# A change to a kernel

A Trainium2 kernel in Tile. Each change is traced through the code before it is run; then its result is given, and at the end why.

## The inputs

From the reference program:

~~~python
D_MODEL = 1024
BATCH = 1
SEQ = 2048
DEPTH = 1
CHUNK = 64
D_MIX = D_MODEL
D_ATT = D_MIX // 2
N_ATT_HEADS = 8
ATT_HEAD_DIM = D_ATT // N_ATT_HEADS
LEFT_CHUNKS = 8
BAND = (LEFT_CHUNKS + 1) * CHUNK
REL_CLIP = 128
D_GLA_V = D_MIX - D_ATT
N_GLA_HEADS = 4
D_GLA_K = D_GLA_V // 2
GLA_HEAD_K = D_GLA_K // N_GLA_HEADS
GLA_HEAD_V = D_GLA_V // N_GLA_HEADS
GLA_LOW_RANK = 16
GLA_TAU = 16.0
D_PLE = 256
LN_EPS = 1e-5
RMS_EPS = 1e-6
DEEPNORM_ALPHA = (2.0 * DEPTH) ** 0.25
DEEPNORM_BETA = (8.0 * DEPTH) ** -0.25
D_IN_PROJ = 4 * D_ATT + 2 * D_GLA_K + 2 * D_GLA_V + GLA_LOW_RANK
kernel_name = "hymba_chunked_attn_gla_deepnorm"
_first_inputs = setup_inputs
_narrow_inputs = setup_inputs
~~~

The reference program's inputs, by name, type and shape:

~~~text
x: float32 [1, 2048, 1024]
p: float32 [1, 1, 2048, 256]
ln_in_g: float32 [1024]
ln_in_b: float32 [1024]
w_in: float32 [1, 1024, 3600]
w_gla_gate: float32 [1, 16, 256]
b_gla_gate: float32 [1, 256]
rel_bias: float32 [1, 8, 257]
gla_norm_g: float32 [1, 4, 128]
w_out: float32 [1, 1024, 1024]
w_ple: float32 [1, 256, 1024]
w_ple_gate: float32 [1, 1024, 1024]
b_ple_gate: float32 [1, 1024]
ln_g: float32 [1, 1024]
ln_b: float32 [1, 1024]
~~~

## The kernel

This version passes the check below. Parts that the changes do not touch are left out, as marked.

~~~python
import heapq
from contextlib import ExitStack
import numpy as np
import concourse.bacc as bacc
import concourse.bass as bass
import concourse.tile as tile
from concourse import mybir
from concourse._compat import with_exitstack
from concourse.bass_utils import run_bass_kernel_spmd
import concourse._compat as _compat
def _quiet(msg, *args, **kwargs):
    kwargs.pop("level", None)
_compat.warn_once_per_call_stack = _quiet
_compat.log.warn_once_per_call_stack = _quiet
try:
    bass.log.warn_once_per_call_stack = _quiet
except Exception:
    pass
F32 = mybir.dt.float32
F32R = mybir.dt.float32r
I32 = mybir.dt.int32
AF = mybir.ActivationFunctionType
OP = mybir.AluOpType
AX = mybir.AxisListType
NEG = -1e30
ALPHA = 2.0 ** 0.25
NU = 61
DELAY = 1
LN_EPS = 1e-5
RMS_EPS = 1e-6
TAU_INV = 1.0 / 16.0
QSCALE = 0.125
# ... lines 33 to 48 left out
):
    nc = tc.nc
    seq = x.shape[0]
    NSB = seq // 1024
    base = ctx.enter_context(tc.tile_pool(name="base", bufs=1))
    pool_w = ctx.enter_context(tc.tile_pool(name="pool_w", bufs=8))
    pool_r = ctx.enter_context(tc.tile_pool(name="pool_r", bufs=2))
    pool_u = ctx.enter_context(tc.tile_pool(name="pool_u", bufs=NU))
    pool_p = ctx.enter_context(tc.tile_pool(name="pool_p", bufs=5))
    pool_t = ctx.enter_context(tc.tile_pool(name="pool_t", bufs=4))
    small = ctx.enter_context(tc.tile_pool(name="small", bufs=4))
    dram = ctx.enter_context(tc.tile_pool(name="dram", bufs=1, space=bass.MemoryType.DRAM))
    pproj = ctx.enter_context(tc.tile_pool(name="pproj", bufs=2, space=bass.MemoryType.PSUM))
    ptp = ctx.enter_context(tc.tile_pool(name="ptp", bufs=1, space=bass.MemoryType.PSUM))
    def U(name, dt=F32):
        return pool_u.tile([128, 512], dt, name=name, tag="u")
# ... lines 65 to 68 left out
    def defer(n, fn, heap=pend):
        clock["n"] += 1
        heapq.heappush(heap, (clock["t"] + n, clock["n"], fn))
    def run_pend(limit, heap=pend):
        while heap and heap[0][0] <= limit:
            heapq.heappop(heap)[2]()
    def step(sd):
        try:
            w = next(sd["gen"])
            sd["due"] += (1 if w is None else w) * sd["scale"]
            sd["done"] += 1
            if sd["done"] == sd["limit"]:
                sd["over"] = True
        except StopIteration:
            sd["over"] = True
    def tick():
        clock["t"] += 1
        run_pend(clock["t"])
        run_pend(clock["t"], lazy)
        for sd in list(sides):
            while not sd["over"] and sd["due"] <= clock["t"]:
                step(sd)
    def set_side(gen, scale=1.0, delay=0.0, limit=None, carry=False):
        sides.append({"gen": gen, "scale": scale, "due": clock["t"] + 1 + delay, "done": 0,
                      "limit": limit, "over": False, "carry": carry})
    def end_sides(every=False):
        for sd in list(sides):
            while not sd["over"] and (every or not sd["carry"]):
                step(sd)
        sides[:] = [sd for sd in sides if not sd["over"]]
    def end_pend():
        run_pend(1 << 60)
# ... lines 101 to 103 left out
    ident = base.tile([128, 128], F32, name="ident")
    anti = base.tile([128, 128], F32, name="anti")
# ... lines 106 to 110 left out
    vecs = base.tile([128, 30], F32, name="vecs")
# ... lines 112 to 114 left out
    hbpg = base.tile([128, 8], F32, name="hbpg")
    nc.vector.tensor_scalar(hbpg, vecs[:, 16:24], 0.5, None, op0=OP.mult)
    nhalf = base.tile([128, 8], F32, name="nhalf")
    nc.vector.memset(nhalf, -0.5)
    state = [[base.tile([128, 128], F32, name=f"st{s}_{i}") for i in range(2)] for s in range(2)]
    for s in range(2):
        nc.vector.memset(state[s][0], 0.0)
    wgt = base.tile([128, 256], F32R, name="wgt")
    def copy_split(src, hi, lo, lo_eng):
        nc.vector.tensor_copy(hi, src)
        lo_eng.tensor_tensor(lo, src, hi.bitcast(F32), op=OP.subtract)
    def rstd_of(var, eps, n):
        v1 = small.tile([128, 4], F32, name="v1")
        nc.vector.tensor_scalar(v1[:, :n], var, eps, None, op0=OP.add)
        r = small.tile([128, 4], F32, name="rstd")
        nc.gpsimd.tensor_tensor(r[:, :n], v1[:, :n], nhalf[:, :n], op=OP.pow)
        return r
    def x_load(sb, g, blocks=range(4)):
        xs = []
        for b in blocks:
            t0 = sb * 1024 + g * 512 + b * 128
            xs.append([U("x"), U("x")])
            for hf in range(2):
                nc.sync.dma_start(xs[-1][hf], x[t0:t0 + 128, hf * 512:(hf + 1) * 512])
        return xs
    def pair_stat(sts):
        mv = small.tile([128, 2, 2], F32, name="bmv2")
        for b, st in enumerate(sts):
            nc.vector.bn_aggr(mv[:, b, :], st)
        return mv, rstd_of(mv[:, :, 1], LN_EPS, 2)
    def pair_nm(mv, r):
        nm = small.tile([128, 2], F32, name="nmr2")
        nc.vector.scalar_tensor_tensor(nm, mv[:, :, 0], -1.0, r[:, 0:2], op0=OP.mult, op1=OP.mult)
        return nm
    def x_stat(xs, blocks):
        sts = []
        for b in blocks:
            st = small.tile([128, 2, 6], F32, name="bst")
            for i, h in enumerate(xs[b]):
                nc.vector.bn_stats(st[:, i, :], h)
            sts.append(st)
            yield
        mr = pair_stat(sts)
        yield
        nm = pair_nm(*mr)
        yield mr[1], nm
    def x_half(t, r, nm, b, eng):
        if eng is nc.scalar:
            nc.scalar.activation(t, t, AF.Identity, bias=nm[:, b:b + 1], scale=r[:, b:b + 1])
        else:
            eng.tensor_scalar(t, t, r[:, b:b + 1], nm[:, b:b + 1], op0=OP.mult, op1=OP.add)
    def x_norm(xs, on_act=False):
        for b in range(4):
            st = small.tile([128, 2, 6], F32, name="bst")
            for i, h in enumerate(xs[b]):
                nc.vector.bn_stats(st[:, i, :], h)
            mv = small.tile([128, 2], F32, name="bmv")
# ... lines 172 to 174 left out
            if on_act:
                nm = small.tile([128, 1], F32, name="nmr")
# ... lines 177 to 183 left out
    def ln_T(g, xs, pst, blocks=range(4)):
        c0 = blocks[0] * 128
        c = slice(c0, c0 + 128 * len(blocks))
        for k in range(8):
            ps = pst()
            for b in blocks:
                nc.tensor.transpose(ps[:, b * 128:(b + 1) * 128],
                                    xs[b][k // 4][:, (k % 4) * 128:(k % 4 + 1) * 128], ident)
            t = U("t")
# ... lines 193 to 196 left out
            copy_split(t[:, c], hT_hi[k][g][:, c], hT_lo[k][g][:, c],
                       nc.vector if k % 2 or len(blocks) < 4 else nc.gpsimd)
            yield
    order = []
    wt = {}
    def w_tile(pool, dt, i, name, tag="w"):
        n = order[i].shape[1] * order[i].shape[2]
        return pool.tile([128, 1088], dt, name=name, tag=tag)[:, 0:n].rearrange(
            "p (k c) -> p k c", c=order[i].shape[2])
    def w_load(i, pool=pool_r, tag="r"):
        if i >= len(order) or i in wt:
            return
        wt[i] = w_tile(pool, F32, i, "wraw", tag)
        nc.sync.dma_start(wt[i], order[i])
    def w_split(i, part=None):
        if i not in wt or isinstance(wt[i], tuple) and len(wt[i]) == 2:
            return
        if part != "lo":
            raw = wt[i]
            hi = w_tile(pool_w, F32R, i, "whi")
            if part == "act":
                nc.scalar.activation(hi, raw, AF.Copy)
            else:
                nc.vector.tensor_copy(hi, raw)
            wt[i] = (raw, hi, None)
        if part in (None, "lo"):
            raw, hi, _ = wt[i]
            lo = w_tile(pool_w, F32R, i, "wlo")
            nc.gpsimd.tensor_tensor(lo, raw, hi.bitcast(F32), op=OP.subtract)
            wt[i] = (hi, lo)
    def w_next(i):
        w_split(i)
        w_load(i + 2)
    def w_done(i):
        del wt[i]
        defer(DELAY, lambda: w_next(i + 4), lazy)
    def gemm(i, ks, c0, rhs, evac, last, cols=slice(0, 512), ps=None, lo_last=False):
        w_split(i)
        hi, lo = wt[i]
        if ps is None:
            ps = pproj.tile([128, 512], F32, name="proj")
# ... lines 238 to 242 left out
        for k, l, m in sum(job, []):
            nc.tensor.matmul(ps[:, cols], lhsT=l[:, c0 + k, :], rhs=rhs(k)[m][:, cols],
                             start=(j == 0), stop=(j == n - 1))
            j += 1
# ... lines 247 to 250 left out
        if evac:
            defer(1, lambda: evac(ps))
    def h_rhs(g):
        return lambda k: (hT_hi[k][g], hT_lo[k][g])
    AQ, AK, AV, AG, GQ, GK, GV, GG = 0, 4, 8, 12, 16, 18, 20, 24
    for sb in range(NSB):
# ... lines 257 to 266 left out
    def take(n):
        c = cur[0]
        cur[0] += n
        return list(range(c, c + n))
    def load_rows():
        rows = []
        for i in range(2):
            for hf in range(2):
                t = pool_p.tile([128, 640], F32, name="rows", tag="p")
                nc.sync.dma_start(t[:, 0:512], bass.AP(
                    tensor=lnrow.tensor, offset=lnrow.offset + i * 1024 + hf * 512,
                    ap=[[0, 128], [1, 512]]))
                rows.append(t[:, 0:512])
        return rows
    def ln_store(sb, g, b, hf, y, rows, eng, mul=None):
        (mul or nc.vector).tensor_tensor(y, y, rows[hf], op=OP.mult)
        eng.tensor_tensor(y, y, rows[2 + hf], op=OP.add)
        ln_put(sb, g, b, hf, y)
    def ln_put(sb, g, b, hf, y):
        t0 = sb * 1024 + g * 512 + b * 128
        nc.sync.dma_start(out[t0:t0 + 128, hf * 512:(hf + 1) * 512], y)
    def ln_out(sb, g, rows, ys, pst):
        for b in range(4):
            st = small.tile([128, 2, 6], F32, name="bst")
            pss = []
            for hf in range(2):
                ps = pst()
                for k in range(4):
                    nc.tensor.transpose(ps[:, k * 128:(k + 1) * 128],
                                        ys[hf * 4 + k][:, b * 128:(b + 1) * 128], ident)
                nc.vector.bn_stats(st[:, hf, :], ps)
                pss.append(ps)
                yield
            mv = small.tile([128, 2], F32, name="bmv")
            nc.vector.bn_aggr(mv, st)
            nm = small.tile([128, 1], F32, name="nmu")
# ... lines 303 to 309 left out
            for hf in range(2):
                nc.vector.scalar_tensor_tensor(y[hf], y[hf], r[:, 0:1], rows[hf],
                                               op0=OP.mult, op1=OP.mult)
                nc.gpsimd.tensor_tensor(y[hf], y[hf], rows[2 + hf], op=OP.add)
                ln_put(sb, g, b, hf, y[hf])
            yield
    def ln_last(sb, g, rows, ys, pst):
        st = [small.tile([128, 8, 6], F32, name="bst8") for _ in range(4)]
        y = [[U("ysb"), U("ysb")] for _ in range(4)]
        pss = {}
        def part(b, ks, ps):
            c = lambda k: slice(k % 4 * 128, k % 4 * 128 + 128)
            for k in ks:
                nc.tensor.transpose(ps[:, c(k)], ys[k][:, b * 128:(b + 1) * 128], ident)
            for k in ks:
                nc.vector.bn_stats(st[b][:, k, :], ps[:, c(k)])
        sc = {}
        def scale(b0):
            mv, r = pair_stat(st[b0:b0 + 2])
            nm = pair_nm(mv, r)
            for b in range(2):
                sc[b0 + b] = mv[:, b, 0:1], r[:, b:b + 1], nm[:, b:b + 1]
        def fin(b, hf, eng, mul=None):
            src = pss[b] if hf else y[b][0]
            nc.scalar.activation(y[b][hf], src, AF.Identity, bias=sc[b][2], scale=sc[b][1])
            ln_store(sb, g, b, hf, y[b][hf], rows, eng, mul)
        def fin_v(b, hf):
            src = pss[b] if hf else y[b][0]
            t = y[b][hf]
            nc.vector.scalar_tensor_tensor(t, src, sc[b][0], rows[hf], op0=OP.subtract, op1=OP.mult)
            nc.vector.scalar_tensor_tensor(t, t, sc[b][1], rows[2 + hf], op0=OP.mult, op1=OP.add)
            ln_put(sb, g, b, hf, t)
        for b in range(4):
            ps = pst(0)
            part(b, range(4), ps)
            nc.scalar.activation(y[b][0], ps, AF.Copy)
            yield 3
        yield 2
# ... lines 348 to 356 left out
        yield 3
        fin(0, 1, nc.gpsimd)
        fin(0, 0, nc.gpsimd)
        yield 1
        for b in range(2, 4):
            pss[b] = pst(b - 2)
            part(b, range(4, 6), pss[b])
        fin(1, 0, nc.gpsimd, nc.gpsimd)
        yield 3.5
        fin(1, 1, nc.gpsimd)
        yield 2
        for b in range(2, 4):
# ... lines 369 to 373 left out
        for b in range(2, 4):
            fin_v(b, 1)
            fin(b, 0, nc.gpsimd)
    def silu_evac(ps, k, g, first):
        t = U("t")
        nc.scalar.activation(t, ps, AF.Tanh, scale=0.5)
        if first:
            mix[k][g] = U("mix")
            nc.vector.scalar_tensor_tensor(mix[k][g], t, 1.0, ps, op0=OP.add, op1=OP.mult)
        else:
            nc.vector.scalar_tensor_tensor(t, t, 1.0, ps, op0=OP.add, op1=OP.mult)
            nc.vector.scalar_tensor_tensor(mix[k][g], t, 0.5, mix[k][g], op0=OP.mult, op1=OP.mult)
    Fd = dram.tile([8, 128, 768], F32, name="relrows")
    khist = dram.tile([4, 2, 128, 512], F32, name="khist")
    vhist = dram.tile([4, 2, 128, 512], F32, name="vhist")
    def rel_load():
        ext = pool_t.tile([128, 6, 256], F32, name="ext", tag="t").rearrange("p a b -> p (a b)")[0:8, 0:768]
        nc.sync.dma_start(ext[:, 511:767], relr[:, 0:256])
        return ext
    def rel_rows(ext):
        nc.vector.memset(ext[:, 767:768], 0.0)
        nc.vector.tensor_copy(ext[:, 0:511], ext[:, 511:512].to_broadcast([8, 511]))
        nc.scalar.dma_start(Fd, ext[:, None, :].to_broadcast([8, 128, 768]))
    def gla_phase(sb):
        es = ExitStack()
        gps = es.enter_context(tc.tile_pool(name="glaps", bufs=1, space=bass.MemoryType.PSUM))
        glrT = [U("glrT", F32R), U("glrT", F32R)]
        for t in glrT:
            nc.gpsimd.memset(t.bitcast(F32), 0.0)
        antib = anti.bitcast(I32)[:, None, :].to_broadcast([128, 2, 128])
        att = []
        ps_tp = lambda: ptp.tile([128, 512], F32, name="tp")
        ps_kv = lambda: gps.tile([128, 512], F32, name="kvp")
        ins = {}
        def ev_q(u):
            def ev(ps):
                ins[u, "q"] = U("gq")
                nc.scalar.activation(ins[u, "q"], ps, AF.Copy, scale=QSCALE)
            return ev
        def ev_k(u):
            def ev(ps):
                ins[u, "k"] = U("gk")
                nc.scalar.activation(ins[u, "k"], ps, AF.Copy)
            return ev
        def gemm_v(i, u, b0, lo_last=False, last=False):
# ... lines 419 to 422 left out
            W = [wt[i + n] if nw > 256 else [t.rearrange("p (k a) c -> p k (a c)", a=2) for t in wt[i + n]]
# ... lines 424 to 429 left out
            for b in (b0, b0 + 1):
                if nw > 256 or b == b0:
                    ps = pproj.tile([128, 512], F32, name="proj")
                c0 = 0 if nw > 256 else b % 2 * 256
                job = [[(k, hT_hi, 0), (k, hT_lo, 0), (k, hT_hi, 1)] for k in range(8)]
                if lo_last:
                    job = [x[:2] for x in job] + [x[2:] for x in job]
                job = sum(job, [])
                for n, (k, h, m) in enumerate(job):
                    nc.tensor.matmul(ps[:, c0:c0 + nw], lhsT=h[k][g][:, b * 128:(b + 1) * 128],
                                     rhs=W[k // 4][m][:, k % 4, :], start=(n == 0), stop=(n == 23))
                    j += 1
                    if j % 8 == 0:
                        tick()
                if nw > 256:
                    defer(1, lambda ps=ps, b=b: ev_vg(ps, u, b))
            if last:
                w_done(i)
                w_done(i + 1)
            if nw == 256:
                v = ins[u, "v"][b0 // 2].rearrange("p b c -> p (b c)")
                defer(1, lambda: nc.scalar.activation(v, ps, AF.Copy))
        def ev_vg(ps, u, b):
            v, gl = ins[u, "v"][b // 2][:, b % 2, :], ins[u, "g"]
            nc.scalar.activation(v, ps[:, 0:256], AF.Copy)
            nc.scalar.activation(gl[:, b * 16:b * 16 + 16], ps[:, 256:272], AF.Copy)
            if b == 3:
                defer(3, lambda: ev_g(u % 2, gl))
        def ev_g(g, gl):
            p2 = ps_kv()
            for b in range(4):
                nc.tensor.transpose(p2[0:16, b * 128:(b + 1) * 128], gl[:, b * 16:b * 16 + 16], ident)
            hl = glrT[g]
            nc.scalar.activation(hl[0:16, :], p2[0:16, :], AF.Copy)
            nc.scalar.activation(hl[64:80, :], p2[0:16, :], AF.Copy)
            nc.vector.tensor_tensor(hl[32:48, :], p2[0:16, :], hl[0:16, :].bitcast(F32), op=OP.subtract)
        def state_split(s, i):
            for h in range(2):
                r, c = slice(64 * h, 64 * h + 64), slice(128 * h, 128 * h + 128)
                copy_split(state[s][i][r, :], sd[i][0][r, c], sd[i][1][r, c], nc.vector)
        def unit(s, g):
            u = 2 * s + g
            q, k = ins.pop((u, "q")), ins.pop((u, "k"))
            v = ins.pop((u, "v"))
            eL, en, L, qf, qn, kf, kd, qp = (U(n) for n in ("eL", "en", "L", "qf", "qn", "kf", "kd", "qp"))
            c8 = lambda t: t.rearrange("p (c t) -> p c t", t=64)
            c42 = lambda t: t.rearrange("p (b c t) -> p b c t", c=2, t=64)
            z = ps_kv()
            nc.tensor.matmul(z, lhsT=wgt[:, s * 128:(s + 1) * 128], rhs=glrT[g], start=True, stop=True)
            bg = bgate[:, s:s + 1]
            yield 1
            nc.scalar.activation(eL, z, AF.Abs, bias=bg)
            nc.scalar.activation(eL, eL, AF.Exp, scale=-1.0)
            vh = [U("gvh", F32R).rearrange("p (b c) -> p b c", c=256) for _ in range(2)]
            vl = [U("gvl", F32R).rearrange("p (b c) -> p b c", c=256) for _ in range(2)]
            for i in range(2):
                copy_split(v[i], vh[i], vl[i], nc.gpsimd)
            nc.vector.tensor_scalar(en, z, bg, 0.0, op0=OP.add, op1=OP.min)
            yield 2
            nc.scalar.activation(eL, eL, AF.Ln, bias=1.0)
            yield 2.2
            nc.vector.tensor_tensor(en, en, eL, op=OP.subtract)
            nc.vector.tensor_tensor_scan(L, mask, en, 0.0, OP.mult, OP.add)
            yield 1.5
            nc.scalar.activation(eL, L, AF.Exp, scale=TAU_INV)
            nc.scalar.activation(en, L, AF.Exp, scale=-TAU_INV)
            Le = c42(L)[:, :, :, 63]
            W = small.tile([128, 4, 2], F32, name="W")
            nc.vector.tensor_tensor(W[:, :, 0], Le[:, :, 0], Le[:, :, 1], op=OP.add)
            nc.vector.tensor_copy(W[:, :, 1], Le[:, :, 1])
            dA = small.tile([128, 4, 2], F32, name="dA")
            yield 1.2
            kn = pool_t.tile([128, 6, 256], F32, name="kn", tag="t").rearrange(
                "p a b -> p (a b)")[:, 0:768].rearrange("p (b a t) -> p b a t", b=4, a=3)
            nc.gpsimd.tensor_tensor(c42(kd), W[:, :, :, None].to_broadcast([128, 4, 2, 64]), c42(L),
                                    op=OP.subtract)
            nc.vector.tensor_tensor(kn[:, :, 1, :], Le[:, :, 0:1].to_broadcast([128, 4, 64]),
                                    c42(L)[:, :, 0, :], op=OP.subtract)
            nc.scalar.activation(dA[:, :, 0], W[:, :, 0], AF.Exp, scale=TAU_INV)
            nc.scalar.activation(dA[:, :, 1], Le[:, :, 0], AF.Exp, scale=TAU_INV)
            nc.vector.tensor_tensor(qf, q, eL, op=OP.mult)
            yield 1.5
            nc.scalar.activation(kn[:, :, 1, :], kn[:, :, 1, :], AF.Exp, scale=TAU_INV)
            nc.scalar.activation(kd, kd, AF.Exp, scale=TAU_INV)
            nc.vector.tensor_tensor(kn[:, :, 0:3:2, :], c42(k), c42(en), op=OP.mult)
            nc.gpsimd.tensor_tensor(qn, q, en, op=OP.mult)
            yield 1.5
            nc.vector.tensor_tensor(kn[:, :, 1, :], kn[:, :, 1, :], c42(k)[:, :, 0, :], op=OP.mult)
            nc.vector.tensor_tensor(kd, kd, k, op=OP.mult)
            nc.gpsimd.tensor_tensor(kf, k, eL, op=OP.mult)
            yield 1.5
            nc.vector.tensor_copy(c42(qp)[:, :, 0, :], c42(qf)[:, :, 0, :])
            nc.vector.tensor_tensor(c42(qp)[:, :, 1, :], c42(qf)[:, :, 1, :],
                                    dA[:, :, 1:2].to_broadcast([128, 4, 64]), op=OP.mult)
            qs = U("qsh", F32R), U("qsl", F32R)
            copy_split(qp, *qs, nc.gpsimd)
            if g == 0:
                state_split(s, 0)
            p2 = ps_kv()
            for b in range(4):
                nc.tensor.transpose(p2[:, b * 128:(b + 1) * 128], kd[:, b * 128:(b + 1) * 128], ident)
            kdT = U("kdTh", F32R), U("kdTl", F32R)
            nc.scalar.activation(kdT[0], p2, AF.Copy)
            nc.vector.tensor_tensor(kdT[1], p2, kdT[0].bitcast(F32), op=OP.subtract)
            yield 2
            def scores(bp):
                CN = [gps.tile([128, 4, 128], F32, name=f"CN{h}") for h in range(2)]
                for bb in range(2):
                    b = 2 * bp + bb
                    for a in range(2):
                        for h in range(2):
                            r = slice(64 * h, 64 * h + 64)
                            t0 = b * 128 + a * 64
                            nc.tensor.matmul(CN[h][:, bb, a * 64:a * 64 + 64],
                                             lhsT=kn[r, b, a:a + 2, :].rearrange("p a t -> p (a t)"),
                                             rhs=qf[r, t0:t0 + 64], start=True, stop=True)
                    for h in range(2):
                        r = slice(64 * h, 64 * h + 64)
                        nc.tensor.matmul(CN[h][:, 2 + bb, :], lhsT=kf[r, b * 128:(b + 1) * 128],
                                         rhs=qn[r, b * 128:(b + 1) * 128], start=True, stop=True)
                for h in range(2):
                    A = att[bp][:, h]
                    nc.scalar.activation(A[0:64], CN[h][0:64, 0:2], AF.Copy)
                    nc.scalar.activation(A[64:128, :, 64:128], CN[h][64:128, 0:2, 64:128], AF.Copy)
                    nc.vector.copy_predicated(A, antib, CN[h][:, 2:4])
            def mid(bp):
                for bb in range(2):
                    b = 2 * bp + bb
                    so, sn = state[s][b % 2], state[s][(b + 1) % 2]
                    kvp = ps_kv()[:, 0:256]
                    for m, (i, w) in enumerate(((0, vh), (0, vl), (1, vh))):
                        nc.tensor.matmul(kvp, lhsT=kdT[i][:, b * 128:(b + 1) * 128], rhs=w[bp][:, bb, :],
                                         start=(m == 0), stop=(m == 2))
                    sh, sl = sd[b % 2]
                    for m, (i, w) in enumerate(((0, sh), (0, sl), (1, sh))):
                        nc.tensor.matmul(O[bp][:, 2 * bb:2 * bb + 2, :].rearrange("p h d -> p (h d)"),
                                         lhsT=qs[i][:, b * 128:(b + 1) * 128], rhs=w, start=(m == 0), stop=False)
                    for h in range(2):
                        nc.tensor.matmul(O[bp][:, 2 * bb + h, :], lhsT=att[bp][:, h, bb, :],
                                         rhs=v[bp][:, bb, h * 128:(h + 1) * 128], start=False, stop=(h == 1))
                    for h in range(2):
                        r = slice(64 * h, 64 * h + 64)
                        nc.vector.scalar_tensor_tensor(sn[r, :], so[r, :], dA[r, b, 0:1],
                                                       kvp[r, h * 128:(h + 1) * 128], op0=OP.mult, op1=OP.add)
                    if g == 0 or b < 3:
                        state_split(s, (b + 1) % 2)
                    yield
            scores(0)
            yield 1.5
            scores(1)
            yield 1.5
            O = [gps.tile([128, 4, 128], F32, name=f"O{h}") for h in range(2)]
            for bp in range(2):
                yield from mid(bp)
            set_side(tail(s, g, O), carry=True)
        def tail(s, g, O):
            sq = [U(f"sq{h}").rearrange("p (b d) -> p b d", b=4) for h in range(2)]
            for h in range(2):
                nc.scalar.activation(sq[h], O[h], AF.Square)
            yield 2
            rs = []
            for h in range(2):
                ss = small.tile([128, 4], F32, name="ss")
                nc.vector.tensor_reduce(ss, sq[h], axis=AX.X, op=OP.add)
                nc.vector.tensor_scalar(ss, ss, 1.0 / 128.0, None, op0=OP.mult)
                rs.append(rstd_of(ss, RMS_EPS, 4))
            yield 3
            for h in range(2):
# ... lines 598 to 600 left out
            for h in range(2):
                p2 = gps.tile([128, 4, 128], F32, name=f"O{h}").rearrange("p a b -> p (a b)")
                for b in range(4):
                    nc.tensor.transpose(p2[:, b * 128:(b + 1) * 128], sq[b // 2][:, b % 2 * 2 + h, :], ident)
                mix[4 + 2 * s + h][g] = U("mix")
                nc.scalar.activation(mix[4 + 2 * s + h][g], p2, AF.Copy,
                                     scale=gnorm[:, 2 * s + h:2 * s + h + 1])
                yield 2
# ... lines 609 to 611 left out
        def four(idx, s, g):
            u = 2 * s + g
            for b0 in (0, 2):
                gemm_v(idx[0], u, b0, last=(g == 1 and b0 == 2))
            gemm(idx[2], 8, 0, h_rhs(g), ev_q(u), g == 1)
            gemm(idx[3], 8, 0, h_rhs(g), ev_k(u), g == 1)
        def head(idx):
            names = ("O0", "O1", "tp")
            n = [0]
            def bank():
                n[0] += 1
                m = names[n[0] % 3]
                return ps_tp() if m == "tp" else gps.tile([128, 4, 128], F32, name=m).rearrange(
                    "p a b -> p (a b)")
            pss = [gps.tile([128, 4, 128], F32, name=f"CN{i}").rearrange("p a b -> p (a b)")
                    for i in range(2)]
            lo, hi = slice(0, 256), slice(256, 512)
            E = mybir.EngineType
            xs = edge["x0"]
            def side():
# ... lines 632 to 641 left out
                for r in (0, 32, 64):
                    r = slice(r, r + 16)
                    nc.vector.tensor_copy(wgt[r, :], wgr[r, :])
                nc.vector.tensor_tensor(wgt[r, :], wgr[r, :], wgt[r, :].bitcast(F32), op=OP.subtract)
# ... lines 646 to 648 left out
            with tc.manual_schedule(engines={E.DVE, E.Activation, E.Pool}):
# ... lines 650 to 654 left out
                w_split(0, "lo")
                for hf, b, eng in ((0, 0, nc.scalar), (0, 1, nc.vector), (1, 0, nc.vector), (1, 1, nc.scalar)):
                    x_half(xs[b][hf], *v, b, eng)
                w_split(1, "act")
                w_split(1, "lo")
                for _ in ln_T(0, xs, bank, range(0, 2)):
                    pass
                w_split(2, "act")
                w_split(2, "lo")
                for v in x_stat(xs, (2, 3)):
                    pass
                w_split(3, "act")
                for hf, b, eng in ((0, 0, nc.scalar), (0, 1, nc.vector), (1, 0, nc.vector), (1, 1, nc.scalar)):
                    x_half(xs[2 + b][hf], *v, b, eng)
                w_split(3, "lo")
                w_load(4)
                w_load(5)
                set_side(side(), delay=8, scale=0.9)
                gemm_v(idx[0], 0, 0, True)
                for m in (2, 3):
                    gemm(idx[m], 8, 0, h_rhs(0), None, False, lo, pss[m - 2], True)
                gemm_v(idx[0], 0, 2)
                for m in (2, 3):
                    gemm(idx[m], 8, 0, h_rhs(0), (ev_q, ev_k)[m - 2](0), False, hi, pss[m - 2])
                end_sides()
                end_pend()
        turn = [0]
        def ps_any():
            turn[0] += 1
            return gps.tile([128, 4, 128], F32, name=("CN0", "CN1", "O0", "O1")[turn[0] % 4]).rearrange(
                "p a b -> p (a b)")
        yield ps_any
        if sb:
            four(a, 0, 0)
        else:
            head(a)
        mask = U("smask")
        nc.gpsimd.memset(mask, 1.0)
        nc.gpsimd.memset(mask.rearrange("p (c t) -> p c t", t=64)[:, :, 0:1], 0.0)
        sd = []
        for i in range(2):
            t = U("sd", F32R)
            nc.gpsimd.memset(t.bitcast(F32), 0.0)
            sd.append((t[:, 0:256], t[:, 256:512]))
            t = U(f"att{i}")
            nc.gpsimd.memset(t, 0.0)
            att.append(t.rearrange("p (h b t) -> p h b t", h=2, b=2))
        end_sides()
        end_pend()
        set_side(unit(0, 0))
        four(a, 0, 1)
        end_sides()
        end_pend()
        set_side(unit(0, 1))
        four(b4, 1, 0)
        end_sides()
        end_pend()
        set_side(unit(1, 0))
        four(b4, 1, 1)
        end_sides()
        end_pend()
        set_side(unit(1, 1))
        for n in range(2):
            for g in range(2):
                gemm(gg[n], 8, 0, h_rhs(g),
                     lambda ps, n=n, g=g: silu_evac(ps, 4 + n, g, False), g == 1)
        end_sides()
        end_pend()
        def close():
            end_sides(True)
            es.close()
        edge["close"] = close
    def attn_phase(sb):
        es = ExitStack()
        aps = None
        Q = {}
        K = {}
        V = {}
        def ev_q(pr, g):
            def ev(ps):
                qh = [U("qh", F32R), U("qh", F32R)]
                ql = [U("ql", F32R), U("ql", F32R)]
                for h in range(2):
                    r = slice(64 * h, 64 * h + 64)
                    for d in (h, 1 - h):
                        o = slice(64 * d, 64 * d + 64)
                        nc.scalar.activation(qh[h][o, :], ps[r, :], AF.Copy, scale=QSCALE)
                    for d in (h, 1 - h):
                        o = slice(64 * d, 64 * d + 64)
                        nc.vector.scalar_tensor_tensor(ql[h][o, :], ps[r, :], QSCALE,
                                                       qh[h][r, :].bitcast(F32),
# ... lines 746 to 748 left out
        def ev_k(pr, g):
            def ev(ps):
                for h in range(2):
                    K[pr, g, h] = t = U("k", F32R)
                    r = slice(64 * h, 64 * h + 64)
                    o = slice(64 - 64 * h, 128 - 64 * h)
                    nc.scalar.activation(t[r, :], ps[r, :], AF.Copy)
                    nc.vector.tensor_tensor(t[o, :], ps[r, :], t[r, :].bitcast(F32), op=OP.subtract)
                    if g == 1 and sb + 1 < NSB:
                        nc.sync.dma_start(khist[pr, h], t.bitcast(F32))
            return ev
        def ev_v(pr, g):
            def ev(ps):
                t = U("t")
                nc.scalar.activation(t, ps, AF.Copy)
                def tr():
                    p2 = ptp.tile([128, 512], F32, name="tp")
                    for b in range(4):
                        nc.tensor.transpose(p2[:, b * 128:(b + 1) * 128],
                                            t[:, b * 128:(b + 1) * 128], ident)
                    p4 = p2.rearrange("p (b h d) -> p b h d", b=4, h=2)
                    for h in range(2):
                        V[pr, g, h] = t2 = U("v", F32R)
                        v3 = t2.rearrange("p (b d) -> p b d", b=4)
                        nc.scalar.activation(v3[:, :, 0:64], p4[:, :, h, :], AF.Copy)
                        nc.vector.tensor_tensor(v3[:, :, 64:128], p4[:, :, h, :],
                                                v3[:, :, 0:64].bitcast(F32), op=OP.subtract)
# ... lines 776 to 779 left out
        def hist(pr, h):
            if sb == 0:
                return
            for d, name, src in ((K, "k", khist), (V, "v", vhist)):
                d[pr, -1, h] = t = U(name, F32R)
                nc.sync.dma_start(t.bitcast(F32), src[pr, h])
        bias = {}
        def load_bias(pr, h):
            f = Fd[:]
            bias[pr, h] = t = pool_p.tile([128, 640], F32, name="bias", tag="p")
            nc.gpsimd.memset(t[64:128, 0:64], NEG)
            nc.gpsimd.memset(t[0:64, 576:640], NEG)
            for r0 in (0, 64):
                nc.sync.dma_start(t[r0:r0 + 64, r0:r0 + 576], bass.AP(
                    tensor=f.tensor, offset=f.offset + (2 * pr + h) * 128 * 768 + 127 + r0 * 768,
                    ap=[[767, 64], [1, 576]]))
        steps = [(pr, g, h, qp, a) for pr in range(4) for g in range(2) for h in range(2)
                 for qp in range(2) for a in range(2)]
        st = {}
        pts = {}
        pvs = {}
        att = {}
        def blk(n):
            pr, g, h, qp, a = steps[n]
            i = sb * 8 + g * 4 + 2 * qp + a
            return i, min(i, 4) + 1
        def S(n):
            pr, g, h, qp, a = steps[n]
            qh, ql = Q[pr, g]
            i, nkb = blk(n)
            j = 2 * qp + a
            ncol = nkb * 128
            ps = aps.tile([128, 1024], F32, name="S")
            lq = qh[h][:, j * 128:(j + 1) * 128]
            r = slice(64 * h, 64 * h + 64)
            ll = ql[h][:, j * 128:(j + 1) * 128]
            n_cur = min(nkb, j + 1) * 128
# ... lines 817 to 820 left out
            for d0, gi, c0, n1 in parts:
                kt = K[pr, gi, h]
                nc.tensor.matmul(ps[:, d0:d0 + n1], lhsT=lq, rhs=kt[:, c0:c0 + n1],
                                 start=True, stop=False)
                nc.tensor.matmul(ps[:, d0:d0 + n1], lhsT=ll, rhs=kt[:, c0:c0 + n1],
                                 start=False, stop=True)
            P = pool_p.tile([128, 640], F32, name="P", tag="p")
            s4 = small.tile([128, 4], F32, name="s4")
# ... lines 829 to 835 left out
        def norm(n):
            ncol = blk(n)[1] * 128
            P, s4 = st[n]
            nc.vector.reciprocal(s4[:, 3:4], s4[:, 2:3])
            nc.gpsimd.tensor_scalar(P[:, :ncol], P[:, :ncol], s4[:, 3:4], 1.0,
                                    op0=OP.mult, op1=OP.mult)
        def T(n):
            a = steps[n][4]
            i, nkb = blk(n)
            P, _ = st.pop(n)
            if a == 0:
                pts[n // 2] = (pool_t.tile([128, 6, 256], F32R, name="PTh", tag="t"),
                               pool_t.tile([128, 6, 256], F32R, name="PTl", tag="t"))
            Th, Tl = pts[n // 2]
            k0 = max(0, i - a - 4)
            d = i - nkb + 1 - k0
            cs = slice(a * 128, (a + 1) * 128)
            for b0 in range(0, nkb, 3):
                nb = min(3, nkb - b0)
                ps = aps.tile([128, 3, 128], F32, name="PT", bufs=2)
                for b in range(nb):
                    nc.tensor.transpose(ps[:, b, :], P[:, (b0 + b) * 128:(b0 + b + 1) * 128], ident)
                ks = slice(d + b0, d + b0 + nb)
                nc.scalar.activation(Th[:, ks, cs], ps[:, :nb, :], AF.Copy)
                nc.vector.tensor_tensor(Tl[:, ks, cs], ps[:, :nb, :], Th[:, ks, cs].bitcast(F32),
                                        op=OP.subtract)
        def PV(n):
            pr, g, h, qp, _ = steps[n]
            i, _ = blk(n - 1)
            Th, Tl = pts.pop(n // 2)
            if qp == 0:
                pvs[pr, g, h] = aps.tile([128, 512], F32, name="PV")
# ... lines 868 to 871 left out
            for m, (T_, b) in enumerate(jobs):
                c0 = 128 if b == i + 1 else 0
                c1 = 128 if b == i - 4 else 256
                gi, kb = b // 4 - 2 * sb, b % 4
                nc.tensor.matmul(pv[:, qp * 256 + c0:qp * 256 + c1],
                                 lhsT=V[pr, gi, h][:, kb * 128:(kb + 1) * 128],
                                 rhs=T_[:, b - k0, c0:c1], start=(m == 0),
                                 stop=(m == len(jobs) - 1))
            if qp == 1:
                fold(pr, g, h)
        def fold(pr, g, h):
            pv = pvs.pop((pr, g, h))
            if h == 0:
                att[pr, g] = U("pvt")
            t = att[pr, g]
            r, o = slice(64 * h, 64 * h + 64), slice(64 - 64 * h, 128 - 64 * h)
            nc.scalar.activation(t[r, :], pv[o, :], AF.Copy)
            nc.vector.tensor_tensor(t[r, :], pv[r, :], t[r, :], op=OP.add)
            if h == 1:
                nc.vector.scalar_tensor_tensor(mix[pr][g], t, 0.5, mix[pr][g],
                                               op0=OP.mult, op1=OP.mult)
                del att[pr, g]
        def attn():
            N = len(steps)
            for n in range(N + 4):
                if 0 <= n - 1 < N:
                    norm(n - 1)
                if n < N:
                    pr, g, h, qp, a = steps[n]
                    if g == 1 and qp == 1 and a == 1 and pr < 3:
                        S(n)
                        load_bias(pr + 1, h)
# ... lines 904 to 913 left out
        for pr in range(4):
            idx = take(4)
            for g in range(2):
# ... lines 917 to 925 left out
                gemm(idx[3], 8, 0, h_rhs(g),
                     lambda ps, pr=pr, g=g: silu_evac(ps, pr, g, True), g == 1)
                end_sides()
                end_pend()
                if aps is None:
                    edge.pop("close")()
                    aps = es.enter_context(tc.tile_pool(name="attnps", bufs=1, space=bass.MemoryType.PSUM))
        gg = take(2)
        set_side(run, scale=0.7, delay=1)
        for g in range(2):
            for n in range(2):
                gemm(gg[n], 8, 0, h_rhs(g),
                     lambda ps, n=n, g=g: silu_evac(ps, 6 + n, g, False), g == 1)
                if n == 1 and g == 0:
                    set_side(mix_split(0), delay=2)
# ... lines 941 to 945 left out
    def mix_split(g):
        for k in (4, 5, 0, 1, 2, 3, 6, 7):
            mh[k][g] = U("mh", F32R)
            if g == 1 and k < 4:
                ml[k][g] = pool_p.tile([128, 640], F32R, name="mlp", tag="p")[:, 0:512]
            else:
                ml[k][g] = U("ml", F32R)
            copy_split(mix[k][g], mh[k][g], ml[k][g], nc.gpsimd if k % 2 else nc.vector)
            yield
    edge = {}
    def out_phase(sb):
        es = ExitStack()
        ops = es.enter_context(tc.tile_pool(name="outps", bufs=1, space=bass.MemoryType.PSUM))
        ps_tq = lambda: ops.tile([128, 512], F32, name="tq", bufs=3)
# ... lines 960 to 962 left out
        def p_T(g):
            big = lambda name, dt: pool_t.tile([128, 6, 256], dt, name=name, tag="t")
            pr_ = big("praw", F32)[:, 0:4, :]
            t0 = sb * 1024 + g * 512
            nc.sync.dma_start(pr_, p[t0:t0 + 512, :].rearrange("(b t) d -> t b d", t=128))
            yield
            yield
            flat = lambda t: t.rearrange("p a b -> p (a b)")[:, 0:1024]
            h_, l_ = flat(big("pTh", F32R)), flat(big("pTl", F32R))
            for k in range(2):
                ps = ps_tq()
                for b in range(4):
                    nc.tensor.transpose(ps[:, b * 128:(b + 1) * 128],
                                        pr_[:, b, k * 128:(k + 1) * 128], ident)
                c = slice(k * 512, (k + 1) * 512)
                nc.scalar.activation(h_[:, c], ps, AF.Copy)
                nc.vector.tensor_tensor(l_[:, c], ps, h_[:, c].bitcast(F32), op=OP.subtract)
                pT[k] = (h_[:, c], l_[:, c])
                yield
        def ev_r(s, g):
            def ev(ps):
                t = U("t")
                nc.vector.scalar_tensor_tensor(t, hT_hi[s][g].bitcast(F32), ALPHA, ps,
                                               op0=OP.mult, op1=OP.add)
                nc.vector.scalar_tensor_tensor(t, hT_lo[s][g].bitcast(F32), ALPHA, t,
                                               op0=OP.mult, op1=OP.add)
                nc.scalar.activation(hT_hi[s][g], t, AF.Copy)
                nc.vector.tensor_tensor(hT_lo[s][g], t, hT_hi[s][g].bitcast(F32), op=OP.subtract)
            return ev
        def ev_ple(s):
            def ev(ps):
                ple[s] = U("ple")
                nc.scalar.activation(ple[s], ps, AF.Copy)
            return ev
        def r_sum(s, g):
            y = ys[g][s] = U("y")
            nc.gpsimd.tensor_tensor(y, hT_hi[s][g].bitcast(F32), hT_lo[s][g].bitcast(F32), op=OP.add)
        def ev_y(s, g, cols=slice(0, 512)):
            def ev(ps):
                t = U("t")[:, cols]
                nc.scalar.activation(t, ps[:, cols], AF.Tanh, scale=0.5, bias=hbpg[:, s:s + 1])
                nc.vector.scalar_tensor_tensor(t, t, 1.0, ple[s][:, cols], op0=OP.add, op1=OP.mult)
                if ys[g][s] is not None:
                    y = ys[g][s][:, cols]
                    nc.vector.scalar_tensor_tensor(y, t, 0.5, y, op0=OP.mult, op1=OP.add)
                    return
                y = ys[g][s] = U("y")
                nc.vector.scalar_tensor_tensor(y, t, 0.5, hT_hi[s][g].bitcast(F32),
                                               op0=OP.mult, op1=OP.add)
                nc.vector.tensor_tensor(y, y, hT_lo[s][g].bitcast(F32), op=OP.add)
# ... lines 1013 to 1017 left out
        for s in range(0, 8, 2):
            for g in range(2):
                if s == 6 and g == 1 and nxt:
                    xs = x_load(sb + 1, 0)
                for n in range(2):
                    gemm(wos[s + n], 8, 0, lambda k, g=g: (mh[k][g], ml[k][g]),
                         ev_r(s + n, g), g == 1)
        end_sides()
        end_pend()
        for g in range(2):
            pw = take(2)
            for s in range(8):
                gemm(pw[s // 4], 2, 2 * (s % 4), lambda k: pT[k], ev_ple(s), s % 4 == 3)
            end_pend()
            if g == 0:
                def side():
                    yield from p_T(1)
                    if nxt:
                        yield from x_norm(xs, True)
                set_side(side(), scale=3)
            else:
                rows = load_rows()
                def side():
                    if nxt:
                        yield from ln_T(0, xs, ps_tq)
                        edge["x"] = x_load(sb + 1, 1)
                    yield from ln_out(sb, 0, rows, ys[0], ps_tq)
                    if nxt:
                        yield from x_norm(edge["x"], True)
                set_side(side(), scale=1.0 if nxt else 1.1)
                if not nxt:
                    bank = lambda n: ptp.tile([128, 512], F32, name="tp") if n else ps_tq()
                    set_side(ln_last(sb, 1, rows, ys[1], bank), delay=32, carry=True)
            idx = take(8)
            whole = 8 if nxt or g == 0 else 4
# ... lines 1053 to 1081 left out
            def side(ps_tp=ps_any):
                yield from ln_T(1, edge["x"], ps_tp)
                yield from ln_out(*edge["out"], ps_tp)
# ... lines 1085 to 1089 left out
_INS = ["x", "p", "wi", "wv", "wo", "wpg", "wple", "vec", "lnrow", "relr", "wgate"]
# ... lines 1091 to 1093 left out
    def slabs(w):
        k, n = w.shape
        return c(w.reshape(k // 128, 128, n // 128, 128).transpose(2, 1, 0, 3))
# ... lines 1097 to 1116 left out
def build(ins, body):
    nc = bacc.Bacc("TRN2", target_bir_lowering=False, num_devices=1)
    args = [nc.dram_tensor(f"in_{n}_dram", ins[n].shape, mybir.dt.from_np(ins[n].dtype),
                           kind="ExternalInput").ap() for n in _INS]
    seq = ins["x"].shape[0]
    o = nc.dram_tensor("out_0_dram", (seq, 1024), F32, kind="ExternalOutput").ap()
    with tile.TileContext(nc) as tc:
        body(tc, *args, o)
    nc.finalize()
    return nc
def kernel(**inputs):
    ins = _layout(inputs)
    nc = build(ins, hymba_layer_kernel)
    r = run_bass_kernel_spmd(nc, [{f"in_{n}_dram": ins[n] for n in _INS}], core_ids=[0])
    return r.results[0]["out_0_dram"].reshape(1, -1, 1024)
~~~

## The check

Each version is built for the chip and then run in the instruction-level simulator with its race detector on. The run must end, and the outputs must be finite and agree with the reference within bounds. A version can fail by a data race, a semaphore race, a deadlock, NaN or inf, wrong values, a read of memory that it has not written, or a refusal by the build. The simulator fills memory that was never written with NaN and refuses most reads of bytes that still belong to an earlier tile. Tile gives a tile its slot at its first write; tiles of one tag take their slots in the order in which the code first writes them, while other ready work may be reordered; a deadlock over slots is found when the kernel is built. The race detector takes semaphore waits and drains, with what follows from them, as order. Queue order serves between TensorE's matmuls and transposes, except in the row-tile case below; on another engine it does not order a compute instruction's write after an earlier compute instruction's read, whatever the distance. It also counts as data races, when nothing orders them, two engines on one PSUM bank and 32-partition quadrant, reads included; two matmuls from different row tiles of one tiling mode into one bank and quadrant; and two Pool instructions in which different Q7 cores both read or both write the same 16 partitions, the cores being counted from each operand's start partition. A wait on an engine's compute instruction covers its earlier compute instructions. Most reads of SBUF or PSUM bytes last written under another tensor's name are refused, padding included.

## Change 1, to the kernel above

~~~diff
--- before.py
+++ after.py
@@ -471,7 +471,12 @@
             u = 2 * s + g
             q, k = ins.pop((u, "q")), ins.pop((u, "k"))
             v = ins.pop((u, "v"))
-            eL, en, L, qf, qn, kf, kd, qp = (U(n) for n in ("eL", "en", "L", "qf", "qn", "kf", "kd", "qp"))
+            eL, en, L, qf, kf, kd, qp = (U(n) for n in ("eL", "en", "L", "qf", "kf", "kd", "qp"))
+            b3 = lambda t: t.rearrange("p (b t) -> p b t", b=4)
+            def heads(dst, e, eng):
+                for h in range(2):
+                    r = slice(64 * h, 64 * h + 64)
+                    eng.tensor_tensor(dst[r, :, h, :], b3(q)[r], b3(e)[r], op=OP.mult)
             c8 = lambda t: t.rearrange("p (c t) -> p c t", t=64)
             c42 = lambda t: t.rearrange("p (b c t) -> p b c t", c=2, t=64)
             z = ps_kv()
@@ -507,12 +512,13 @@
                                     c42(L)[:, :, 0, :], op=OP.subtract)
             nc.scalar.activation(dA[:, :, 0], W[:, :, 0], AF.Exp, scale=TAU_INV)
             nc.scalar.activation(dA[:, :, 1], Le[:, :, 0], AF.Exp, scale=TAU_INV)
-            nc.vector.tensor_tensor(qf, q, eL, op=OP.mult)
+            heads(qd[0], eL, nc.vector)
+            nc.gpsimd.tensor_tensor(qf, q, eL, op=OP.mult)
             yield 1.5
             nc.scalar.activation(kn[:, :, 1, :], kn[:, :, 1, :], AF.Exp, scale=TAU_INV)
             nc.scalar.activation(kd, kd, AF.Exp, scale=TAU_INV)
             nc.vector.tensor_tensor(kn[:, :, 0:3:2, :], c42(k), c42(en), op=OP.mult)
-            nc.gpsimd.tensor_tensor(qn, q, en, op=OP.mult)
+            heads(qd[1], en, nc.gpsimd)
             yield 1.5
             nc.vector.tensor_tensor(kn[:, :, 1, :], kn[:, :, 1, :], c42(k)[:, :, 0, :], op=OP.mult)
             nc.vector.tensor_tensor(kd, kd, k, op=OP.mult)
@@ -533,25 +539,22 @@
             nc.vector.tensor_tensor(kdT[1], p2, kdT[0].bitcast(F32), op=OP.subtract)
             yield 2
             def scores(bp):
-                CN = [gps.tile([128, 4, 128], F32, name=f"CN{h}") for h in range(2)]
+                C, N = [gps.tile([128, 2, 2, 128], F32, name=f"CN{i}") for i in range(2)]
                 for bb in range(2):
                     b = 2 * bp + bb
                     for a in range(2):
-                        for h in range(2):
-                            r = slice(64 * h, 64 * h + 64)
-                            t0 = b * 128 + a * 64
-                            nc.tensor.matmul(CN[h][:, bb, a * 64:a * 64 + 64],
-                                             lhsT=kn[r, b, a:a + 2, :].rearrange("p a t -> p (a t)"),
-                                             rhs=qf[r, t0:t0 + 64], start=True, stop=True)
-                    for h in range(2):
-                        r = slice(64 * h, 64 * h + 64)
-                        nc.tensor.matmul(CN[h][:, 2 + bb, :], lhsT=kf[r, b * 128:(b + 1) * 128],
-                                         rhs=qn[r, b * 128:(b + 1) * 128], start=True, stop=True)
+                        nc.tensor.matmul(C[:, bb, a, :],
+                                         lhsT=kn[:, b, a:a + 2, :].rearrange("p a t -> p (a t)"),
+                                         rhs=qd[0][:, b, :, a * 64:a * 64 + 64], start=True, stop=True)
+                    nc.tensor.matmul(N[:, bb].rearrange("p h t -> p (h t)"), lhsT=kf[:, b * 128:(b + 1) * 128],
+                                     rhs=qd[1][:, b].rearrange("p h t -> p (h t)"), start=True, stop=True)
+                C = C.rearrange("p b a (h t) -> p b a h t", h=2)
                 for h in range(2):
                     A = att[bp][:, h]
-                    nc.scalar.activation(A[0:64], CN[h][0:64, 0:2], AF.Copy)
-                    nc.scalar.activation(A[64:128, :, 64:128], CN[h][64:128, 0:2, 64:128], AF.Copy)
-                    nc.vector.copy_predicated(A, antib, CN[h][:, 2:4])
+                    A4 = A.rearrange("p b (a t) -> p b a t", a=2)
+                    nc.scalar.activation(A4[0:64], C[0:64, :, :, h, :], AF.Copy)
+                    nc.scalar.activation(A4[64:128, :, 1, :], C[64:128, :, 1, h, :], AF.Copy)
+                    nc.vector.copy_predicated(A, antib, N[:, :, h, :])
             def mid(bp):
                 for bb in range(2):
                     b = 2 * bp + bb
@@ -692,7 +695,11 @@
         nc.gpsimd.memset(mask, 1.0)
         nc.gpsimd.memset(mask.rearrange("p (c t) -> p c t", t=64)[:, :, 0:1], 0.0)
         sd = []
+        qd = []
         for i in range(2):
+            t = pool_t.tile([128, 6, 256], F32, name="qd", tag="t").rearrange("p a b -> p (a b)")[:, 0:1024]
+            nc.gpsimd.memset(t, 0.0)
+            qd.append(t.rearrange("p (b h t) -> p b h t", b=4, h=2))
             t = U("sd", F32R)
             nc.gpsimd.memset(t.bitcast(F32), 0.0)
             sd.append((t[:, 0:256], t[:, 256:512]))
~~~

### Trace

1. The hunks, in order.
- Hunk 1: drops the "u" tile `qn`; adds `b3` and `heads(dst, e, eng)`, which writes `dst[r, :, h, :]` for two 64-partition halves.
- Hunk 2: `heads(qd[0], eL, nc.vector)` is new; `qf` moves from VectorE to GpSimd; `qn` becomes `heads(qd[1], en, nc.gpsimd)`.
- Hunk 3: `scores` uses PSUM tiles `C`, `N` (tags CN0, CN1, shape [128,2,2,128]); matmuls contract over 128 partitions; copies into `att` are re-indexed.
- Hunk 4: two tiles `qd` in `pool_t`, tag "t", zeroed by GpSimd, viewed as (b=4, h=2, t=128).

2. Slots of tag "t". `pool_t` has `bufs=4`. Its users are `ext`, `kn`, `PTh`/`PTl`, `praw`/`pTh`/`pTl` and now `qd`. Tile size is unchanged, so the tag does not grow. Question: can five be live at once?
- The two `qd` tiles are first written at the memset after `four(a, 0, 0)` or `head(a)`. Their last readers are the matmuls of `scores(1)` in `unit(1, 1)`.
- Each unit takes one `kn`, last read in its own `scores(1)`. `end_sides()` finishes a unit's code before the next is set. That gives 2 + 1 = 3, and 4 when the next `kn` overlaps.
- sb = 0: `ext` is last read by `nc.scalar.dma_start(Fd, ...)`. The calls of `rel_load` and `rel_rows` are left out. Even if `ext` stays live, 2 + 1 + 1 = 4 fits, and the next `kn` waits only for the previous unit's `scores`, which is earlier in the code.
- sb = 1: the `pT` tiles of `out_phase(0)` are last read by the `ev_ple` gemms of g = 1, which come before `gla_phase(1)`. Those slots free without help from any GLA instruction.
- Attention: `PTh`/`PTl` are first written after `gla_phase` has run its final `end_sides()`, and neither `tail` nor `mix_split` reads `qd`. All four slots come back.
No cycle forms on the printed lines.

3. Who writes `qd` before its first read? The memset covers columns 0..1023, and the view (4·2·128 = 1024) reads exactly those. `heads` writes rows 0..63 at h = 0 and rows 64..127 at h = 1. The blocks (rows 0..63, h = 1) and (rows 64..127, h = 0) are never rewritten and keep 0.0 through all four units. Each super-block allocates and zeroes a fresh pair, so no bytes under another name are read.

4. Operands of `heads`. For h = 1, `dst[64:128, :, 1, :]` has shape [64,4,128] with steps 256 and 1. `b3(q)[r]` and `b3(e)[r]` are [64,4,128], starting at partition 64. Both inputs and the output start in the same quadrant, which is what the Trainium skill, "VectorE: DVE Perf Modes", asks of two SBUF inputs. All operands are F32 in SBUF, so GpSimd may take them.

5. GpSimd neighbours. Sequence in a unit: `kd` subtract, `qf = q*eL` (128 partitions from 0), `heads` h = 0 (start 0), `heads` h = 1 (start 64), `kf = k*eL`. Question: do different Q7 cores touch the same 16 partitions?
- Counted from each operand's start, h = 1 uses cores 0..3 on partitions 64..127 of `q`, `en` and `qd[1]`.
- The `qf` instruction reads `q` partitions 64..127 with cores 4..7. Both read the same partitions of `q` with different cores, which is the pattern the check names.
- Before the change GpSimd read `q` once only, from partition 0, so the pair is new.
- What lies between them: `qf` waits for `eL` from ScalarE. h = 1 waits for `en`, from ScalarE, issued before `qf`. Neither wait involves GpSimd completion. A read after a read is not among the RAW, WAR and WAW dependencies that Tile tracks.
- Is there an indirect order? h = 0 and h = 1 write `qd[1]`, whose earlier readers are the previous unit's matmuls; these do not follow this unit's `qf`. If overlap were tracked per whole tile, h = 1 would wait on h = 0, and a wait on that instruction covers the earlier `qf`. The regions are disjoint in partitions, so such a wait is not shown by the code.
- The memset of `qd[1]` (cores 4..7 on rows 64..127) against h = 1 (cores 0..3) overlaps in bytes, a WAW that Tile orders.
- `load_bias` writes `t[64:128, 0:64]` on GpSimd from partition 64, but its partner memset covers rows 0..63, so it forms no such pair and settles nothing here.
- The Trainium skill, "GPSIMD Engine Reference", states that consecutive Pool instructions are not a barrier between the cores, so queue order does not close this.
Finding: the reads of `q[64:128]` by `qf` and by `heads` h = 1 are unordered on the printed lines, from `unit(0, 0)` onward. The Trainium skill does not say whether Tile adds an edge for this case.

6. Values of `C`. For b = 0, a = 1: `lhsT` = `kn[:, 0, 1:3, :]`, 128 columns; `rhs` = `qd[0][:, 0, :, 64:128]`, shape [128,2,64]. Output column h·64 + t sums over 128 rows, and the other head's rows meet zeros. This equals the old `CN[h][:, bb, 64:128]`, provided `kn` is finite. The output `C[:, bb, a, :]` is flat 128 columns against a [2,64] moving pattern; the element counts agree, and whether the builder demands equal shapes is not shown.

7. Values of `N` and the copies. `N[:, bb]` has 256 columns (h, t); `N[:, :, h, :]` is [128,2,128], matching `A` and `antib`. `A4[0:64]` and `C[0:64, :, :, h, :]` are both [64,2,2,64]. `A4[64:128, :, 1, :]` is the old `A[64:128, :, 64:128]`. The mapping is the same for bp = 0 and bp = 1.

8. PSUM. Each tile is 512 fp32, one bank, as before. Every matmul has `start=True, stop=True`; by the Trainium skill, "PSUM — Partial Sum Buffer", that clears bits and leaves data, so finished columns survive. All matmuls now use the full 128 rows, so no row-tile pair remains. ScalarE reads only `C` and VectorE only `N`. Overlapping writes into `A` by the two engines are tracked dependencies.

9. Other moved accesses. `qf` is now read only by the VectorE ops that form `qp`, a tracked RAW across engines. `qf` and `kf` both read `eL` from partition 0 with the same cores. Overwriting `qd` in the next unit is a tracked WAR on the matmuls. `en` has one GpSimd reader per half.

10. Weighing. Slots, initial writes, indices and banks close. The shape mismatch of step 6 is a possible refusal at build, unsupported by any printed rule. The pair in step 5 fits a race that the check names, arises in the first unit, and no printed line orders it; only an edge added by the framework would. The forecast is a data race on `q` between the two GpSimd instructions.

Verdict before the run: it fails with a data race (chance of passing: 42 in 100).

### Result

The version passed the check.

## Why change 1 passed

A near version failed with a data race:

~~~text
PsumBankConflict: PSUM bank conflict (core 0): PE WRITE(CN1_934) and the earlier PE WRITE(CN1_934) both use PSUM bank 4, partitions 0-31, and nothing orders them: the earlier instruction is PE instruction #384 and engine PE is only synchronized with PE instructions through #369. PSUM collision: two Tensor Engine matmuls from different row tiles (stationary operands at SBUF partitions 0 and 64, tiling mode 64x128) write the same PSUM bank quadrant (partitions 0-127 and 0-127) without ordering. The PE array runs different row tiles of one tiling mode concurrently; on trn2 this is NRT error 1004 (PSUM_COLLISION) at 4 or more fp32 columns per matmul and silently wrong sums at 1-2 columns.
[cut]
~~~

From that version to this one (the hunks that bear on the fault; one other is left out):

~~~diff
--- before.py
+++ after.py
@@ -472,5 +472,10 @@
             q, k = ins.pop((u, "q")), ins.pop((u, "k"))
             v = ins.pop((u, "v"))
-            eL, en, L, qf, qn, kf, kd, qp = (U(n) for n in ("eL", "en", "L", "qf", "qn", "kf", "kd", "qp"))
+            eL, en, L, qf, kf, kd, qp = (U(n) for n in ("eL", "en", "L", "qf", "kf", "kd", "qp"))
+            b3 = lambda t: t.rearrange("p (b t) -> p b t", b=4)
+            def heads(dst, e, eng):
+                for h in range(2):
+                    r = slice(64 * h, 64 * h + 64)
+                    eng.tensor_tensor(dst[r, :, h, :], b3(q)[r], b3(e)[r], op=OP.mult)
             c8 = lambda t: t.rearrange("p (c t) -> p c t", t=64)
             c42 = lambda t: t.rearrange("p (b c t) -> p b c t", c=2, t=64)
@@ -518,5 +519,5 @@
             nc.scalar.activation(kd, kd, AF.Exp, scale=TAU_INV)
             nc.vector.tensor_tensor(kn[:, :, 0:3:2, :], c42(k), c42(en), op=OP.mult)
-            nc.gpsimd.tensor_tensor(qn, q, en, op=OP.mult)
+            heads(qd[1], en, nc.gpsimd)
             yield 1.5
             nc.vector.tensor_tensor(kn[:, :, 1, :], kn[:, :, 1, :], c42(k)[:, :, 0, :], op=OP.mult)
@@ -545,9 +546,7 @@
                         nc.tensor.matmul(C[:, bb, a, :],
                                          lhsT=kn[:, b, a:a + 2, :].rearrange("p a t -> p (a t)"),
-                                         rhs=qd[bp][:, bb, :, a * 64:a * 64 + 64], start=True, stop=True)
-                    for h in range(2):
-                        r = slice(64 * h, 64 * h + 64)
-                        nc.tensor.matmul(N[:, bb, h, :], lhsT=kf[r, b * 128:(b + 1) * 128],
-                                         rhs=qn[r, b * 128:(b + 1) * 128], start=True, stop=True)
+                                         rhs=qd[0][:, b, :, a * 64:a * 64 + 64], start=True, stop=True)
+                    nc.tensor.matmul(N[:, bb].rearrange("p h t -> p (h t)"), lhsT=kf[:, b * 128:(b + 1) * 128],
+                                     rhs=qd[1][:, b].rearrange("p h t -> p (h t)"), start=True, stop=True)
                 C = C.rearrange("p b a (h t) -> p b a h t", h=2)
                 for h in range(2):
@@ -699,7 +698,7 @@
         qd = []
         for i in range(2):
-            t = U("qd")
+            t = pool_t.tile([128, 6, 256], F32, name="qd", tag="t").rearrange("p a b -> p (a b)")[:, 0:1024]
             nc.gpsimd.memset(t, 0.0)
-            qd.append(t.rearrange("p (b h t) -> p b h t", b=2, h=2))
+            qd.append(t.rearrange("p (b h t) -> p b h t", b=4, h=2))
             t = U("sd", F32R)
             nc.gpsimd.memset(t.bitcast(F32), 0.0)
~~~

The weak place is the bank of `N` (tag CN1), which now holds both heads. The message's rule: matmuls from different row tiles of one tiling mode may not write one bank and quadrant unordered. The Trainium skill, "PSUM — Partial Sum Buffer", agrees, including error 1004 at 4 or more fp32 columns.

The near version wrote `N[:, bb, h, :]` with `lhsT=kf[r, b * 128:(b + 1) * 128]`, for h = 0 and 1. That matches the message: stationary operands at partitions 0 and 64, mode 64x128, both into `CN1_934`, bank 4. The kernel before the change had the same 64-row matmuls, protected by `CN[h]`, one bank per head.

This version issues one matmul with `lhsT=kf[:, b * 128:(b + 1) * 128]` and `rhs=qd[1][:, b]`. All 128 rows take part, so no row-tile pair exists. The heads stay apart through zeros: `nc.gpsimd.memset(t, 0.0)` clears 1024 columns (4·2·128), and `heads(qd[1], en, nc.gpsimd)` writes only `dst[r, :, h, :]`. The output is 256 fp32 columns, half of the bank.

The GpSimd pair on `q[64:128]` stands in the passing version and raised no race. No printed line orders it; Tile likely adds the wait. On the chip: not run.

The trace in hindsight. Step 10 went wrong: "The forecast is a data race on `q` between the two GpSimd instructions". The finding of step 5, that no printed line orders the two reads, stands, but it does not show that the built kernel lacks an order. Step 5 assumed that Tile orders only RAW, WAR and WAW; step 10 still ranked that assumption above a pass.

Step 5 also dismissed the evidence: `load_bias` "forms no such pair". Only the partner memset was compared. The check's rule speaks of the same 16 partitions, not the same bytes. `nc.gpsimd.memset(t[64:128, 0:64], NEG)` writes partitions 64..127 with cores 0..3, while the GpSimd `tensor_scalar` in `norm` writes them with cores 4..7. The passing kernel thus likely held such pairs already, with no wait written by hand.

Step 6's shape doubt, 128 flat columns against a [2,64] pattern, did not stop the build. Step 8 closed the real risk correctly; the counts of steps 2, 3, 6 and 7 recount.

To carry over. When a change puts two heads into one PSUM bank, check the start partition and row count of every `lhsT` that writes it: 64-row operands at 0 and 64 in one tiling mode may not write one bank and quadrant unordered; separate banks, or one 128-row matmul against a zero-padded `rhs`, avoid this. Before forecasting a GpSimd core race under Tile, compare the passing kernel's GpSimd operands that start at partition 64 with all their GpSimd neighbours.
